# A change to a kernel

A Trainium2 kernel in raw Bass. Each change is traced through the code before it is run; then its result is given, and at the end why.

## The inputs

From the reference program:

~~~python
D_MODEL = 1024
BATCH = 1
SEQ = 512
DEPTH = 2
CHUNK = 64
N_MIXERS = 2
HEAD_DIM_GDN = 128
N_HEADS_GDN = D_MODEL // HEAD_DIM_GDN
GDN_DIM = N_HEADS_GDN * HEAD_DIM_GDN
CONV_K = 4
HEAD_DIM_FOX = 64
N_HEADS_FOX = D_MODEL // HEAD_DIM_FOX
FOX_DIM = N_HEADS_FOX * HEAD_DIM_FOX
Q_BLOCK = 128
N_GROUPS = 4
EXPERTS_PER_GROUP = 8
TOP_K = 2
D_EXPERT = D_MODEL // 4
EPS = 1e-6
kernel_name = 'hybrid_gdn_fox_hmoe_adaln'
_drawn_inputs = setup_inputs
def setup_inputs(seed: int = 0) -> dict:
    key = jax.random.key(seed)
    ks = jax.random.split(key, 24)
    nrm = lambda k, shape, s: jax.random.normal(k, shape, jnp.float32) * s
    n_a = (DEPTH + 1) // N_MIXERS
    n_b = DEPTH // N_MIXERS
    gdn_in = 4 * GDN_DIM + 2 * N_HEADS_GDN
    fox_in = 4 * FOX_DIM + N_HEADS_FOX
    dt = jnp.exp(jax.random.uniform(ks[7], (n_a, N_HEADS_GDN), jnp.float32,
                                    minval=math.log(1e-3), maxval=math.log(1e-1)))
    return {
        'x': nrm(ks[0], (BATCH, SEQ, D_MODEL), 1.0),
        'c': nrm(ks[1], (BATCH, D_MODEL), 1.0),
        'ada_w': nrm(ks[2], (DEPTH, D_MODEL, 6 * D_MODEL), 0.5 * D_MODEL ** -0.5),
        'ada_b': nrm(ks[3], (DEPTH, 6 * D_MODEL), 0.02),
        'gdn_w_in': nrm(ks[4], (n_a, D_MODEL, gdn_in), D_MODEL ** -0.5),
        'gdn_conv': nrm(ks[5], (n_a, CONV_K, 3 * GDN_DIM), CONV_K ** -0.5),
        'gdn_a_log': jnp.log(jax.random.uniform(ks[6], (n_a, N_HEADS_GDN), jnp.float32, minval=1.0, maxval=16.0)),
        'gdn_dt_bias': dt + jnp.log(-jnp.expm1(-dt)),
        'gdn_norm': 1.0 + nrm(ks[8], (n_a, HEAD_DIM_GDN), 0.02),
        'gdn_w_out': nrm(ks[9], (n_a, GDN_DIM, D_MODEL), GDN_DIM ** -0.5),
        'fox_w_in': nrm(ks[10], (n_b, D_MODEL, fox_in), D_MODEL ** -0.5),
        'fox_b_f': 3.0 + nrm(ks[11], (n_b, N_HEADS_FOX), 0.5),
        'fox_q_norm': 1.0 + nrm(ks[12], (n_b, HEAD_DIM_FOX), 0.02),
        'fox_k_norm': 1.0 + nrm(ks[13], (n_b, HEAD_DIM_FOX), 0.02),
        'fox_w_out': nrm(ks[14], (n_b, FOX_DIM, D_MODEL), FOX_DIM ** -0.5),
        'moe_w_group': nrm(ks[15], (DEPTH, D_MODEL, N_GROUPS), D_MODEL ** -0.5),
        'moe_b_group': nrm(ks[16], (DEPTH, N_GROUPS), 0.01),
        'moe_w_router': nrm(ks[17], (DEPTH, D_MODEL, N_GROUPS * EXPERTS_PER_GROUP), D_MODEL ** -0.5),
        'moe_b_router': nrm(ks[18], (DEPTH, N_GROUPS * EXPERTS_PER_GROUP), 0.01),
        'moe_w_gate_up': nrm(ks[19], (DEPTH, N_GROUPS, EXPERTS_PER_GROUP, D_MODEL, 2 * D_EXPERT), D_MODEL ** -0.5),
        'moe_w_down': nrm(ks[20], (DEPTH, N_GROUPS, EXPERTS_PER_GROUP, D_EXPERT, D_MODEL), D_EXPERT ** -0.5),
        'final_norm': 1.0 + nrm(ks[21], (D_MODEL,), 0.02),
    }
def setup_inputs(seed=0):
    import zlib
    import numpy as np
    out = dict(_drawn_inputs(seed))
    spreads = {}
    factors = {'gdn_norm': 6.449,
     'fox_b_f': 21.624,
     'fox_q_norm': 33.433,
     'fox_k_norm': 30.823,
     'moe_b_group': 30.096,
     'moe_b_router': 26.563,
     'final_norm': 7.515}
    for name, (base, spread) in spreads.items():
        noise = np.random.default_rng([zlib.crc32(name.encode()), seed]).standard_normal(out[name].shape)
        drawn = base * np.exp(spread * noise) if base else spread * noise
        out[name] = __import__('jax').numpy.asarray(drawn.astype(out[name].dtype))
    for name, factor in factors.items():
        out[name] = (out[name] * factor).astype(out[name].dtype)
    return out
~~~

## The kernel

This version passes the check below. Parts that the changes do not touch are left out, as marked.

~~~python
from contextlib import ExitStack
import numpy as np
import concourse.bass as bass
from concourse import mybir
F32 = mybir.dt.float32
F32R = mybir.dt.float32r
I32 = mybir.dt.int32
ALU = mybir.AluOpType
ACT = mybir.ActivationFunctionType
AX_X = mybir.AxisListType.X
P = 128
T, D = 512, 1024
NT, KD = T // P, D // P
H = 8
NG, EPG = 4, 8
NE = NG * EPG
DE = 256
CONV = 4
LEVELS = 7
# ... lines 20 to 27 left out
MIX_W = 16 * H // 2 + 16
C = 64
# ... lines 30 to 56 left out
ITEMS, RANK_AT, BASE, CAP = expert_plan()
NI, NP = len(ITEMS), len(RANK_AT)
ENDS = [max(s for s in range(NI) if p in ITEMS[s]) for p in range(NP)]
NO_ROW = 8192
GDN, FOX = 0, 1
def ds(i, n):
    return bass.ds(i, n)
class Link:
    def __init__(self, eng, sem, passed=None):
        self.eng, self.sem, self.base, self.k, self.passed = eng, sem, 0, 0, passed
# ... lines 67 to 83 left out
def build(nc, x, rows, ada_w, ada_b, gdn_w, gdn_ab, gdn_a_log, gdn_dt_bias, gdn_w_out,
          fox_w, fox_f, fox_b_f, fox_w_out, moe_rout_w, moe_rout_b, moe_w_gate_up, moe_w_down, final_norm, out):
    ctx = ExitStack()
    with ctx:
# ... lines 88 to 93 left out
        def sem(name):
            return ctx.enter_context(nc.semaphore(name))
        def sems(name, n):
            return [sem(f"{name}{i}") for i in range(n)]
        ada_rows = nc.dram_tensor("ada_rows", (12, 4, ADA_W), F32, kind="Internal").ap()
        ada_row = lambda i: ada_rows[i:i + 1].rearrange("a j c -> a (j c)")
# ... lines 100 to 104 left out
        X = sb("X", [P, NT, D])
        hT_at = sb_next()
        hT = sb("hT", [P, KD, T])
        wr_at = sb_next()
        Wr = sb("Wr", [P, 4, KD, 512])
# ... lines 110 to 113 left out
        Dr = sb("Dr", [P, 2, 2048])
        shift_scale = sb("shift_scale", [P, 2, D])
        shiftB, scaleB = shift_scale[:, 0, :], shift_scale[:, 1, :]
        gateB = sb("gateB", [P, D])
        ident = sb("ident", [P, P])
        ones = sb("ones", [P, P])
        upto = sb("upto", [P, P])
        before = sb("before", [P, P])
        halves = sb("halves", [P, P])
        negmask = sb("negmask", [P, LEVELS, P])
# ... lines 124 to 134 left out
        fW = sb("fW", [P, KD, 2 * H])
# ... lines 136 to 143 left out
        modc = sb("modc", [P, 2, KD])
        ss = sb("ss", [P, NT])
        rstd = sb("rstd", [P, NT])
# ... lines 147 to 150 left out
        AR = 33 * 512
        arena = sb("arena", [P, AR])
# ... lines 153 to 171 left out
        hrow = [cv(D) for _ in range(2)]
# ... lines 173 to 190 left out
        S = cv(P)
# ... lines 192 to 214 left out
        xgT = [cv(4, P) for _ in range(2)]
        sg = [cv(P) for _ in range(2)]
        ac = [cv(P) for _ in range(2)]
        acT = [cv(P) for _ in range(2)]
        yo = [cv(512) for _ in range(2)]
# ... lines 220 to 231 left out
        gm, gz, gp, m1, m2, e21, w1, w2 = (cv(NT) for _ in range(8))
# ... lines 233 to 255 left out
        nextra = cv(1, dt=I32)
        sidx = cv(4, 1, dt=I32)
# ... lines 258 to 265 stand in the diff
        small_in, small2_in = sem("small_in"), sem("small2_in")
        x_in = sem("x_in")
# ... lines 268 to 271 left out
        dve_link, act_link, pool_link = sem("dve_link"), sem("act_link"), sem("pool_link")
# ... lines 273 to 276 left out
        h_mod, ab_ps = sem("h_mod"), sem("ab_ps")
        ada_ps, ada_rowok = sem("ada_ps"), sem("ada_rowok")
        ada_out = sems("ada_out", 2)
        bc_in = sem("bc_in")
        gate_in = sem("gate_in")
        mix_w = sems("mix_w", 2)
# ... lines 283 to 286 left out
        n_rs, n_h, n_tr, n_ta, n_tb = sem("n_rs"), sem("n_h"), sem("n_tr"), sem("n_ta"), sem("n_tb")
# ... lines 288 to 294 left out
        decay_ps, decay_act, decay_dve = sem("decay_ps"), sem("decay_act"), sem("decay_dve")
# ... lines 296 to 299 left out
        v_ps, k_ps, kq_ps = sem("v_ps"), sem("k_ps"), sem("kq_ps")
        vb_ok, kd_ok, at_ok, qkt_ok, xt_ok = sem("vb_ok"), sem("kd_ok"), sem("at_ok"), sem("qkt_ok"), sem("xt_ok")
# ... lines 302 to 308 stand in the diff
        cum_out, cb_in, cbt_ok = sem("cum_out"), sem("cb_in"), sem("cbt_ok")
        sc_ps, sc_ok, pr_ok, pn_ok, pt_ps, pt_ok, pv_ps = (sem(n) for n in ("sc_ps", "sc_ok", "pr_ok", "pn_ok", "pt_ps", "pt_ok", "pv_ps"))
# ... lines 311 to 313 left out
        y_in = ada_first
        slots_ps = sem("slots_ps")
        fin_ok = sem("fin_ok")
        M = {n: sem(f"moe_{n}") for n in ("xt_ps", "xt", "gu_ps", "sg", "ac", "at_ps", "at", "dn_ps", "yo", "cp_g", "cp_s")}
        M["xg"] = sems("moe_xg", 4)
        M["y"] = sems("moe_y", 2)
        M["done"] = sem("moe_done")
        more_free = sem("more_free")
        more_pe, more_dve, more_act = sem("more_pe"), sem("more_dve"), sem("more_act")
        more_cp = sems("more_cp", 2)
        more_xg = [sems(f"more_xg{i}_", 2) for i in range(2)]
        more_up, more_down, more_y = sems("more_up", 2), sems("more_down", 2), sems("more_y", 2)
# ... lines 326 to 329 left out
        def _(sp):
            pairs = [0, 0]
            def load(dst, src, s, slow=False):
                sp.dma_start(dst, src, allow_slow_non_contiguous=slow).then_inc(s, 16)
# ... lines 334 to 337 left out
            def section_loads(w, h, slot, s):
                load(Wr[:, slot].rearrange("p k n -> p (k n)"), w[ds(h, 1)].rearrange("a p n -> p (a n)"), s)
# ... lines 340 to 357 left out
            def expert_load(i, e, slot):
                load(up_rows[slot], moe_w_gate_up[i, ds(e, 1)].rearrange("a p n -> p (a n)"), moe_w[slot])
# ... lines 360 to 381 left out
            def after_projection(layer):
                sp.wait_ge((proj_ps, fpj_ps)[layer], 4 * H)
                out_load((gdn_w_out, fox_w_out)[layer], 1, 1, mix_w[1])
                if layer == 0:
                    load(X[:], x.rearrange("a (n p) d -> p (a n) d", p=P), x_in)
# ... lines 387 to 393 stand in the diff
                out_load(gdn_w_out, 0, 0, mix_w[0])
            ada_loads(0, (0, 1))
# ... lines 396 to 403 left out
            def sublayer_rows(layer):
# ... lines 405 to 407 left out
                if layer == 1:
                    sp.wait_ge(wo_ok, WO)
                for j in range(2):
                    load(modq[:, layer, j, :], ada_row(layer * 6 + 3 + j)[0].rearrange("(k p) -> p k", p=P), modq_in, slow=True)
                load(gateB[:], ada_row(layer * 6 + 2)[0].partition_broadcast(P), gate_in)
                if layer == 0:
                    sp.wait_ge(ot_ok, H)
                else:
# ... lines 416 to 421 stand in the diff
                if i == 0:
                    sp.wait_ge(ada_part, ADA_PER_HEAD * ADA_HEADS)
# ... lines 424 to 439 stand in the diff
                    down_load(i, e, e)
                def expert_at(p):
                    return sp.value_load(order_i[0:1, RANK_AT[p]:RANK_AT[p] + 1], min_val=0, max_val=NE - 1)
                sp.wait_ge(idx_ok, 4 * i + 2)
                for s in range(NI):
                    for p in range(FIRST, NP):
                        if ENDS[p - SLOTS] == s:
                            e = expert_at(p)
                            sp.wait_ge(m["gu_ps"], B + s + 1)
                            expert_load(i, e, p % SLOTS)
                    for p in range(FIRST, NP):
                        if ENDS[p - SLOTS] == s - 1:
# ... lines 452 to 467 stand in the diff
                        up_more(es[u], u)
# ... lines 469 to 472 left out
                with sp.If(n_p > 1):
                    with sp.Fori(1, n_p) as j:
                        es = pair_of(j)
                        for u in range(2):
                            sp.wait_ge(more_pe, so_far(pairs, i, j) * 8 + (3 + u))
                            up_more(es[u], u)
                        for u in range(2):
                            sp.wait_ge(more_pe, so_far(pairs, i, j) * 8 + (6 + 2 * u))
                            down_more(es[u], u)
                with sp.Else():
                    sp.nop()
# ... lines 484 to 489 stand in the diff
                             y_in[n])
            sublayer_rows(0)
            experts(0)
# ... lines 493 to 505 stand in the diff
            def bias_rows(p):
                after(sp, cbt_ok, p * 2)
                load(cbS.rearrange("p a t -> p (a t)"),
                     cum_rows[ds(p * 2, 2), :].rearrange("a t -> (a t)").partition_broadcast(P), cb_in)
# ... lines 510 to 523 left out
            sp.wait_ge(M["dn_ps"], 2 * NI)
# ... lines 525 to 531 left out
        def _(pe):
            pairs = [0, 0]
            mm = nc.tensor.matmul
# ... lines 535 to 540 stand in the diff
                    hT_ready(phase, n - 2)
                for k in range(KD):
                    last = tr(PS[2 + 2 * (n % 2) + k // 4][:, (k % 4) * P:(k % 4) * P + P],
                              hrow[n % 2][:, k * P:k * P + P], ident[:])
                last.then_inc(n_tr, 1)
            def hT_ready(phase, n):
                pe.wait_ge(n_ta, 4 * phase + n + 1)
                pe.wait_ge(n_tb, 4 * phase + n + 1)
            def narrow(phase, tiles, w, width):
                for n in tiles:
                    hT_ready(phase, n)
                    if phase % 2 and n == 0:
                        pe.wait_ge(r_pos, 4 * (phase // 2) + 1)
                    for k in range(KD):
                        last = mm(PS[6][:, n * width:(n + 1) * width], tile(hT[:, k, :], n), w[:, k, :],
                                  start=(k == 0), stop=(k == KD - 1))
                return last
# ... lines 558 to 729 left out
            def step(s, slot):
                delta(s - 1, lambda a, b: project(s, slot, a, b), 1 - slot)
# ... lines 732 to 770 left out
            def experts(i):
# ... lines 772 to 789 left out
                def gate_up_parts(out_bank, rows_t, w):
                    for k in range(KD):
                        at = rows_t[:, k % 4, C * (k // 4):C * (k // 4) + C]
                        for g in range(2):
                            last = mm(out_bank[C * g:C * g + C, 0:DE], at, w[:, k, g * DE:g * DE + DE], start=(k == 0), stop=(k == KD - 1))
                    return last
                def down_parts(out_bank, act_t, w):
                    for k in range(2):
                        for g in range(2):
                            last = mm(out_bank[C * g:C * g + C, :], act_t[:, C * k:C * k + C],
                                      w[:, k * D + g * 512:k * D + g * 512 + 512], start=(k == 0), stop=(k == 1))
                    return last
# ... lines 802 to 866 left out
                pe.wait_ge(m["yo"], B + NI)
                if i == 0:
                    pe.sem_inc(more_pe, 8)
                with pe.If(n_p > 0):
                    with pe.Fori(0, n_p) as j:
                        jj = so_far(pairs, i, j)
                        for u in range(2):
# ... lines 874 to 898 stand in the diff
                for n in range(NT):
                    for a in range(n + 1):
                        last = mm(tile(PS[5], n)[0:w16, :], lf[:, a * w16:(a + 1) * w16], (upto if a == n else ones)[:],
                                  start=(a == 0), stop=(a == n))
                last.then_inc(decay_ps, 1)
            def project_pair(p, slot, a, b):
                for f in range(a, b):
                    m, k = f // KD, f % KD
                    if m == 0:
                        pe.wait_ge(w_lo_pool, p * KD + (2 * KD + k + 1))
                    if m == 0 and isinstance(p, int) and p == 0:
                        pe.wait_ge(h_lo, KD + k + 1)
                    if k == 0:
                        after(pe, fev, p * 4 + (m - 1))
                    last = mm3(PS[m % 2][:], Whi[:, slot * KD + k, m * P:m * P + P], Wlo[:, slot * KD + k, m * P:m * P + P],
                               hHi[:, k, :], hLo[:, k, :], k)
                    if k == KD - 1:
                        last.then_inc(fpj_ps, 1)
            def attend(p, fill):
# ... lines 918 to 936 left out
                for qt in range(NT):
# ... lines 938 to 956 left out
                    for n in range(qt + 1):
                        for a in range(2):
# ... lines 959 to 965 stand in the diff
            def pair_step(s, slot):
                attend(s - 1, lambda a, b: project_pair(s, slot, a, b))
# ... lines 968 to 975 left out
        def _(act):
            pairs = [0, 0]
            A = nc.scalar.activation
            link = Link(act, act_link)
            eps_ap, one_ap = eps_c[:, 0:1], eps_c[:, 1:2]
            def cp(dst, src):
                return nc.scalar.copy(dst, src)
            def log_exp_tables():
                nc.scalar.preload_act_table_set("natural_log_exp_and_others")
            def rsqrt(dst, src, scale, bias, tmp=None):
# ... lines 986 to 995 stand in the diff
            def h_parts(phase):
                act.wait_ge(n_h, 4 * phase + NT)
                if phase:
                    act.wait_ge(x_out, 16 * NT)
                act.wait_ge(n_tb, 4 * phase + NT)
                act.wait_ge(n_ta, 4 * phase + NT)
                for k in range(KD):
                    cp(hHi[:, k, :], hT[:, k, :]).then_inc(h_hi, 1)
            def rstd_tile(phase, n):
                link(A(sq_junk, X[:, n, :], ACT.Square, accum_out=ss[:, n:n + 1]))
# ... lines 1006 to 1030 stand in the diff
            act.wait_ge(small_in, 16 * 4)
            act.wait_ge(cols_ok, 2)
            A(cact[:], cols[:, 96:104], ACT.Silu).then_inc(act_setup, 1)
# ... lines 1034 to 1040 left out
            act.wait_ge(mix_w[0], 16)
            weights_hi(0, range(KD))
            act.wait_ge(n_h, NT)
            for k in range(KD):
                act.wait_ge(h_mod, k + 1)
                cp(hHi[:, k, :], hT[:, k, :]).then_inc(h_hi, 1)
            act.wait_ge(small2_in, 16 * 6)
            link(A(nega[:], nega[:], ACT.Exp))
            nc.scalar.mul(nega[:], nega[:], -1.0).then_inc(act_setup, 1)
# ... lines 1050 to 1064 left out
            def delta(d, s, take, par, w_n=None):
                act.wait_ge(k_ps, d + 1)
                for n in range(NT):
                    ins = A(aT[:, n * P:n * P + P], PS[3][:, n * P:n * P + P], ACT.Square, accum_out=ssk[:, n:n + 1])
# ... lines 1069 to 1126 left out
            def step(s, slot, w_n=None):
                delta(s - 1, s, lambda m: take_product(s, m), (slot + 1) % 2, w_n)
# ... lines 1129 to 1146 left out
            def experts(i):
                m = M
                B = i * NI
# ... lines 1150 to 1152 left out
                A(e21, e21, ACT.Exp).then_inc(r_e, 1)
                def silu(e, u):
                    act.wait_ge(m["gu_ps"], e + (B + 1))
                    if not isinstance(e, int) or e >= 2:
                        act.wait_ge(m["ac"], e + (B - 1))
                    A(sg[u], PS[u][:, 0:P], ACT.Silu).then_inc(m["sg"], 1)
                def act_turned(e, u):
                    act.wait_ge(m["at_ps"], e + (B + 1))
# ... lines 1161 to 1197 stand in the diff
                        for u in range(2):
                            act.wait_ge(more_pe, jj * 8 + (11 + u))
                            A(sg[u], PS[u][:, 0:P], ACT.Silu).then_inc(more_act, 1)
# ... lines 1201 to 1210 stand in the diff
                log_exp_tables()
            experts(0)
# ... lines 1213 to 1216 left out
            A(tf2, tf2, ACT.Ln, bias=one_ap).then_inc(decay_act, 1)
            def take_pair(p, m):
                act.wait_ge(fpj_ps, p * 4 + (m + 1))
                if m < 2:
# ... lines 1221 to 1223 left out
                    ins = cp(qkr[m], PS[m][:])
                elif m == 2:
                    after(act, vt_ps, p)
                    ins = cp(vT, PS[0][:])
                else:
                    after(act, sgt_ok, p)
                    ins = A(eg, PS[1][:], ACT.Exp, scale=-1.0)
# ... lines 1231 to 1282 left out
        def _(dve):
            pairs = [0, 0]
            TT, TS, STT = nc.vector.tensor_tensor, nc.vector.tensor_scalar, nc.vector.scalar_tensor_tensor
# ... lines 1286 to 1295 left out
            TS(negtri[:], upto[:], -1.0, -NEG, ALU.add, ALU.mult)
            for l in range(LEVELS):
                link(TS(xl, xi, l, None, ALU.logical_shift_right))
                link(TS(xf, xl, 1.0, -1.0, ALU.is_equal, ALU.mult))
# ... lines 1300 to 1306 stand in the diff
                if n >= 2:
                    if phase % 2:
                        dve.wait_ge(hr_out[n % 2], 16 * (2 * (phase // 2) + n // 2))
                    else:
                        dve.wait_ge(n_tr, 4 * phase + n - 1)
                link(STT(out=hrow[n % 2], in0=X[:, n, :], scalar=rstd[:, n:n + 1], in1=scaleB, op0=ALU.mult, op1=ALU.mult))
# ... lines 1313 to 1318 stand in the diff
                if n >= 2:
                    dve.wait_ge(n_tr, n - 1)
                TS(hrow[n % 2], X[:, n, :], rstd[:, n:n + 1], None, ALU.mult).then_inc(n_h, 1)
# ... lines 1322 to 1331 left out
            link(TS(of_k(modc[:, 1, :]), made[:, 1], 1.0, None, ALU.add))
            dve.wait_ge(n_ta, NT)
            for k in range(KD):
                TS(hT[:, k, :], hT[:, k, :], modc[:, 1, k:k + 1], modc[:, 0, k:k + 1], ALU.mult, ALU.add).then_inc(h_mod, 1)
# ... lines 1336 to 1343 stand in the diff
            dve.wait_ge(ab_ps, KD)
            dve.wait_ge(small2_in, 16 * 6)
# ... lines 1346 to 1356 left out
            dve.wait_ge(decay_ps, 1)
# ... lines 1358 to 1361 left out
            TS(nbeg, nbeg, -1.0, None, ALU.mult).then_inc(decay_dve, 1)
# ... lines 1363 to 1365 left out
            def conv(s, m, taps_now=range(CONV)):
                src = cin[m % 2]
                for j in taps_now:
# ... lines 1369 to 1373 left out
                    else:
                        ins = STT(out=qkv[m], in0=src[:, j:j + T], scalar=tap, in1=qkv[m], op0=ALU.mult, op1=ALU.add)
# ... lines 1376 to 1379 left out
            def exponents(d):
                dve.wait_ge(gb_ps, d + 1)
                for n in range(NT):
                    cs = slice(n * P, n * P + P)
                    ins = STT(out=dT[:, cs], in0=PS[2][:, cs], scalar=gc[:, ds(d * NT + n, 1)], in1=negtri[:],
# ... lines 1385 to 1394 left out
            def delta(d, s, par, split=True):
# ... lines 1396 to 1402 left out
                for n in range(NT):
                    cs = slice(n * P, n * P + P)
                    ins = STT(out=aT[:, cs], in0=product(n, 1), scalar=bj[:, n:n + 1], in1=dT[:, cs], op0=ALU.mult, op1=ALU.mult)
# ... lines 1406 to 1409 left out
                for n in range(NT):
                    cs = slice(n * P, n * P + P)
                    ins = STT(out=qkT[:, cs], in0=product(n, 0), scalar=rk[:, n:n + 1], in1=dT[:, cs], op0=ALU.mult, op1=ALU.mult)
# ... lines 1413 to 1467 left out
            def out_projection(layer):
                phase = 2 * layer + 1
                dve.wait_ge(modq_in, 32 * (layer + 1))
                link(TS(modq[:, layer, 1, :], modq[:, layer, 1, :], 1.0, None, ALU.add))
                dve.wait_ge(slots_ps, 4 * layer + 1)
                TT(routB[:, layer, :], routB[:, layer, :], PS[3][:, 0:NG + NE], ALU.add)
                for k in range(KD):
# ... lines 1475 to 1481 stand in the diff
                    dve.wait_ge(wo_ps, layer * 2 * NT + u + 1)
                    if u > 0:
                        dve.wait_ge(wo_ok, layer * WO + u)
                    link(TT(ymul, PS[u % 2][:], gateB[:, cs], ALU.mult))
                    TT(X[:, n, cs], X[:, n, cs], ymul, ALU.add).then_inc(wo_ok, 1)
# ... lines 1487 to 1496 left out
            def route(i):
# ... lines 1498 to 1501 left out
                for n in range(NT):
                    ins = STT(out=lg[:, n, :], in0=PS[6][:, n * (NG + NE):(n + 1) * (NG + NE)], scalar=rstd[:, n:n + 1], in1=routB[:, i, :],
# ... lines 1504 to 1642 left out
            def experts(i):
                m = M
                B = i * NI
                def rows(e, u):
                    dve.wait_ge(m["xt_ps"], e + (B + 1))
                    if not isinstance(e, int) or e >= 2:
                        dve.wait_ge(m["gu_ps"], e + (B - 1))
                    cpv(xgT[u].rearrange("p k j -> p (k j)"), PS[2 + u][:]).then_inc(m["xt"], 1)
                def product(e, u):
                    dve.wait_ge(m["sg"], e + (B + 1))
# ... lines 1653 to 1662 stand in the diff
                step(0, 0)
                item_rows()
                step(1, 1)
                place_in(FIRST, NI, 4 * i + 2)
# ... lines 1667 to 1672 stand in the diff
                more_places()
                step(5, 1)
# ... lines 1675 to 1678 left out
                step(7, 3)
                slot_table(4 * i + 4, NI, NI + MORE)
                step(8, 0)
# ... lines 1682 to 1693 stand in the diff
                        for u in range(2):
# ... lines 1695 to 1727 stand in the diff
            out_projection(0)
# ... lines 1729 to 1735 stand in the diff
            link(TS(tf2, tf1, -1.0, None, ALU.mult))
# ... lines 1737 to 1743 stand in the diff
                STT(out=qh, in0=qkr[0], scalar=cols[:, 105:106], in1=sqr[0], op0=ALU.mult, op1=ALU.mult).then_inc(qkh_ok, 1)
                dve.wait_ge(fr_ok, p * 2 + 2)
                STT(out=kh, in0=qkr[1], scalar=cols[:, 106:107], in1=sqr[1], op0=ALU.mult, op1=ALU.mult).then_inc(qkh_ok, 1)
                for qt in range(NT):
                    w = (qt + 1) * P
                    for a in range(2):
# ... lines 1750 to 1754 left out
                        dve.sem_inc(dve_passed, 1)
# ... lines 1756 to 1758 left out
                        TS(nmx[:, u:u + 1], mx[:, u:u + 1], -1.0, None, ALU.mult).then_inc(sc_ok, 1)
# ... lines 1760 to 1780 left out
        def _(pool):
# ... lines 1782 to 1846 left out
            def experts(i):
# ... lines 1848 to 1918 left out
                with pool.If(n_p > 0):
                    with pool.Fori(0, n_p) as j:
                        jj = so_far(pairs, i, j)
                        for u in range(2):
                            pool.wait_ge(more_pe, jj * 8 + (9 + u))
# ... lines 1924 to 1927 left out
                            gather(u, more_xg[i][u])
# ... lines 1929 to 1935 stand in the diff
                            pool.wait_ge(more_y[u], jj * 16 + 16)
                        pool.sem_inc(more_free, 1)
                    for u in range(2):
# ... lines 1939 to 1946 stand in the diff
            for e in range(FIRST):
                g.memset(firsts[:, e:e + 1], float((FIRST - e) * 2 * T * NE))
                g.memset(jump[:, e:e + 1], float(C * (NI - 2 - e)))
            for r in range(NE):
                g.memset(plan[:, 0, r:r + 1], float(BASE[r]))
                ins = g.memset(plan[:, 1, r:r + 1], float(CAP[r]))
            ins.then_inc(consts, 1)
# ... lines 1954 to 1974 left out
def laid_out(a):
# ... lines 1976 to 1978 left out
    rows = np.zeros((P, P), np.float32)
    rows[0:CONV * 24] = a["gdn_conv"].reshape(CONV * 24, P)
    rows[96:104] = a["c"].reshape(KD, P)
    rows[104] = a["gdn_norm"][0]
# ... lines 1983 to 2022 left out
~~~

## The check

Each version is built for the chip and then run in the instruction-level simulator with its race detector on. The run must end, and the outputs must be finite and agree with the reference within bounds. A version can fail by a data race, a semaphore race, a deadlock, NaN or inf, wrong values, a read of memory that it has not written, or a refusal by the build. The simulator fills memory that was never written with NaN and refuses most reads of bytes that still belong to an earlier tile.

## Change 1, to the kernel above

~~~diff
--- before.py
+++ after.py
@@ -258,8 +258,10 @@
         gidx_i = cv(4, 1, dt=I32)
         hT_rows = hT[:].rearrange("p k t -> p (k t)")
         down_w = [Dr[:, 0, :], Dr[:, 1, :], hT_rows[:, 0:2048], hT_rows[:, 2048:4096], shift_scale[:].rearrange("p s d -> p (s d)")]
-        up_rows = [Wr[:, u].rearrange("p k n -> p (k n)") for u in (2, 3, 0, 1)] + [arena[:, 0:KD * T]]
+        up_rows = [arena[:, 0:KD * T] if u is None else Wr[:, u].rearrange("p k n -> p (k n)") for u in (3, 1, None, 0, 2)]
+        more_rows = [arena[:, 0:KD * T], hT_rows]
         up_w = [w.rearrange("p (k n) -> p k n", k=KD) for w in up_rows]
+        gate_halves = gateB[:, 0:512]
         Y = [arena[:, a:a + NT * D].rearrange("p (n d) -> p n d", n=NT) for a in (0, 8 * D)]
         PS = [ctx.enter_context(nc.psum_tensor(f"PS{i}", [P, 512], F32)) for i in range(8)]
         consts = sem("consts")
@@ -302,7 +304,7 @@
         nt_ok, x1_ps, x1_ok, p_ps, p_ok, lv_ps, lv_ok = (sem(n) for n in ("nt_ok", "x1_ps", "x1_ok", "p_ps", "p_ok", "lv_ps", "lv_ok"))
         wt_ps, wt_ok, vn_ps, vn_ok, s_ps, s_ok = (sem(n) for n in ("wt_ps", "wt_ok", "vn_ps", "vn_ok", "s_ps", "s_ok"))
         o_ps, osq_ok, osum_ok, sso_ps, ro_ok, ot_ok = (sem(n) for n in ("o_ps", "osq_ok", "osum_ok", "sso_ps", "ro_ok", "ot_ok"))
-        wo_ps, wo_ok, y1_ok = sem("wo_ps"), sem("wo_ok"), sem("y1_ok")
+        wo_ps, wo_ok, modc_in = sem("wo_ps"), sem("wo_ok"), sem("modc_in")
         fpj_ps, fev = sem("fpj_ps"), sem("fev")
         fs_ps, fr_ok, qkh_ok = sem("fs_ps"), sem("fr_ok"), sem("qkh_ok")
         vt_ps, vs_ok, sgt_ok = sem("vt_ps"), sem("vs_ok"), sem("sgt_ok")
@@ -387,7 +389,7 @@
                 else:
                     sp.wait_ge(x_out, 16 * NT)
                     load(X[:], x_rows.rearrange("(n p) d -> p n d", p=P), x_in)
-                for e in range(2):
+                for e in (0, 4):
                     expert_load(layer, e, e)
             def first_out_load():
                 sp.wait_ge(proj_ps, 4 * 7)
@@ -416,6 +418,9 @@
                     sp.wait_ge(n_h, 12)
                 load(shiftB, ada_row(layer * 6 + 3)[0].partition_broadcast(P), bc_in)
                 load(scaleB, ada_row(layer * 6 + 4)[0].partition_broadcast(P), bc_in)
+                if layer == 0:
+                    for j in range(2):
+                        load(modc[:, j, :], ada_row(6 + j)[0].rearrange("(k p) -> p k", p=P), modc_in, slow=True)
             def experts(i):
                 m = M
                 B = i * NI
@@ -424,16 +429,17 @@
                 for e in range(2):
                     down_load(i, e, e)
                 sp.wait_ge(wo_ps, i * 2 * NT + NT)
-                expert_load(i, 2, 2)
+                expert_load(i, 3, 3)
                 for n in range(NT):
                     sp.wait_ge(n_h, 4 * (2 * i + 1) + n + 1)
                     load(h_rows[i][n * P:n * P + P, :], hrow[n % 2], hr_out[n % 2])
                     if n == 1:
                         sp.wait_ge(wo_ps, (i + 1) * 2 * NT)
-                        expert_load(i, 3, 3)
-                        expert_load(i, 4, 4)
+                        expert_load(i, 1, 1)
+                        expert_load(i, 2, 2)
                 sp.wait_ge(wo_ok, i * WO + 2 * NT)
-                load(gateB[:], ada_row(i * 6 + 5)[0].partition_broadcast(P), gate_in)
+                for g in range(2):
+                    load(gate_halves[C * g:C * g + C, :], ada_row(i * 6 + 5)[0, 512 * g:512 * g + 512].partition_broadcast(C), gate_in)
                 sp.wait_ge(r_ps, i + 1)
                 down_load(i, 4, 4)
                 for e in range(2, 4):
@@ -452,16 +458,20 @@
                             e = expert_at(p)
                             sp.wait_ge(m["dn_ps"], B + s)
                             down_load(i, e, p % SLOTS)
+                if i == 0:
+                    for p in range(2):
+                        sp.wait_ge(m["gu_ps"], max(ENDS[q] for q in ((28, 29), (30, 31))[p]) + 1)
+                        section_loads(fox_w, p, p, mix_w[p])
                 sp.wait_ge(idx_ok, 4 * i + 4)
                 n_p = sp.value_load(nextra[0:1, 0:1], min_val=0, max_val=PAIRS)
                 pairs[i] = n_p
                 def pair_of(j):
                     return [sp.value_load(item_i[0:1, ds(j * 2 + u, 1)], min_val=0, max_val=NE - 1) for u in range(2)]
                 def up_more(e, u):
-                    load(Wr[:, 2 + u].rearrange("p k n -> p (k n)"), moe_w_gate_up[i, ds(e, 1)].rearrange("a p n -> p (a n)"), more_up[u])
+                    load(more_rows[u], moe_w_gate_up[i, ds(e, 1)].rearrange("a p n -> p (a n)"), more_up[u])
                 def down_more(e, u):
-                    load(Wr[:, u, 0:4].rearrange("p k n -> p (k n)"), moe_w_down[i, ds(e, 1)].rearrange("a p n -> p (a n)"), more_down[u])
-                sp.wait_ge(m["gu_ps"], B + NI)
+                    load(Dr[:, u, :], moe_w_down[i, ds(e, 1)].rearrange("a p n -> p (a n)"), more_down[u])
+                sp.wait_ge(m["dn_ps"], B + NI)
                 with sp.If(n_p > 0):
                     es = pair_of(0)
                     for u in range(2):
@@ -484,6 +494,8 @@
                 sp.nop()
             def combine_load(i):
                 sp.wait_ge(M["done"], i + 1)
+                for u in range(2):
+                    sp.wait_ge(M["y"][u], 8 * NI * (i + 1))
                 for n in range(NT):
                     for k in range(2):
                         load(Y[k][:, n, :], y_rows[i][2 * (k * T + n * P):2 * (k * T + n * P + P), :].rearrange("(p h) c -> p (h c)", h=2),
@@ -493,13 +505,8 @@
             def pair_load(p, slot, n):
                 after(sp, fpj_ps, n * 4)
                 section_loads(fox_w, p, slot, mix_w[slot])
-            sp.wait_ge(M["dn_ps"], NI)
-            load(shiftB, ada_row(1 * 6 + 0)[0].partition_broadcast(P), bc_in)
-            load(scaleB, ada_row(1 * 6 + 1)[0].partition_broadcast(P), bc_in)
             sp.wait_ge(more_pe, so_far(pairs, 0, pairs[0]) * 8 + 8)
             combine_load(0)
-            pair_load(0, 0, 0)
-            pair_load(1, 1, 0)
             for n in range(NT):
                 sp.wait_ge(wo_ok, 2 * NT + n + 1)
                 load(x_rows[n * P:n * P + P, :], X[:, n, :], x_out)
@@ -535,6 +542,9 @@
             tr = nc.tensor.transpose
             def tile(ap, n):
                 return ap[:, n * P:n * P + P]
+            def busy(products):
+                for _ in range(products):
+                    mm(PS[7][:], ident[:], negmask[:, 0:4, :].rearrange("p l j -> p (l j)"), start=True, stop=True)
             def norm_transposes(phase, n):
                 pe.wait_ge(n_h, 4 * phase + n + 1)
                 if n >= 2:
@@ -874,25 +884,27 @@
                             pe.wait_ge(more_xg[i][u], j * 16 + 16)
                             turn_rows(xg[u], 2 + u).then_inc(more_pe, 1)
                         for u in range(2):
-                            pe.wait_ge(more_dve, jj * 4 + (u + 1))
+                            pe.wait_ge(more_dve, jj * 6 + (u + 1))
                             pe.wait_ge(more_up[u], jj * 16 + 16)
-                            gate_up_parts(PS[u], xgT[u], Wr[:, 2 + u]).then_inc(more_pe, 1)
+                            gate_up_parts(PS[u], xgT[u], more_rows[u].rearrange("p (k n) -> p k n", k=KD)).then_inc(more_pe, 1)
                         for u in range(2):
-                            pe.wait_ge(more_dve, jj * 4 + (u + 3))
+                            pe.wait_ge(more_dve, jj * 6 + (u + 3))
                             tr(tile(PS[4], 0), ac[u], ident[:]).then_inc(more_pe, 1)
-                            pe.wait_ge(more_act, jj * 6 + (9 + 2 * u))
+                            pe.wait_ge(more_act, jj * 4 + (7 + u))
                             pe.wait_ge(more_down[u], jj * 16 + 16)
-                            down_parts(PS[6 + u], acT[u], Wr[:, u, 0:4].rearrange("p k n -> p (k n)")).then_inc(more_pe, 1)
+                            down_parts(PS[6 + u], acT[u], Dr[:, u, :]).then_inc(more_pe, 1)
                 with pe.Else():
                     pe.nop()
                 pe.nop()
             out_projection(0, mix_w, ot_ok, H)
             experts(0)
+            pe.wait_ge(y_in[0], 32 * 2)
+            busy(3)
             for n in range(NT):
                 norm_transposes(2, n)
-                if n > 0:
-                    narrow(2, [n - 1], fW, 2 * H)
-            narrow(2, [NT - 1], fW, 2 * H).then_inc(decay_ps, 1)
+                if n < NT - 1:
+                    busy(1)
+                    narrow(2, [n], fW, 2 * H)
             def gate_sums():
                 pe.wait_ge(decay_dve, 6)
                 w16 = 2 * H
@@ -959,7 +971,14 @@
                             last = mm(tile(PS[6], qt)[64 * a:64 * a + 64, :], vS[:, n, 64 * a:64 * a + 64], tile(pT[a], n),
                                       start=(n == 0), stop=(n == qt))
                     last.then_inc(pv_ps, 1)
-            project_pair(0, 0, 0, 2 * KD)
+            hT_ready(2, NT - 1)
+            for k in range(KD + 2):
+                if k < KD:
+                    mm(PS[6][:, (NT - 1) * 2 * H:NT * 2 * H], tile(hT[:, k, :], NT - 1), fW[:, k, :],
+                       start=(k == 0), stop=(k == KD - 1)).then_inc(ab_ps, 1)
+                if k >= 2:
+                    project_pair(0, 0, k - 2, k - 1)
+            project_pair(0, 0, KD, 2 * KD)
             gate_sums()
             project_pair(0, 0, 2 * KD, 4 * KD)
             pe.wait_ge(decay_dve, 7)
@@ -986,10 +1005,6 @@
                 tmp = dst if tmp is None else tmp
                 link(A(tmp, src, ACT.Ln, bias=eps_ap[0:dst.shape[0]], scale=scale))
                 return A(dst, tmp, ACT.Exp, bias=bias, scale=-0.5)
-            def scaled_rows(phase, n):
-                i = phase // 2 - 1
-                act.wait_ge(y_in[n], 32 * (i + 2))
-                nc.scalar.mul(Y[0][:, n, :], Y[0][:, n, :], w1[:, n:n + 1]).then_inc(y1_ok, 1)
             def weights_hi(slot, pieces):
                 for k in pieces:
                     cp(Whi[:, slot * KD + k, :], Wr[:, slot, k, :]).then_inc(w_hi, 1)
@@ -1006,25 +1021,24 @@
                 rsqrt(rstd[:, n:n + 1], ss[:, n:n + 1], 1.0 / D, 0.0, ss[:, n:n + 1]).then_inc(n_rs, 1)
             def norm(phase):
                 for n in range(NT):
-                    if phase in (2, 4):
-                        if n == 0:
-                            scaled_rows(phase, 0)
-                        if n < NT - 1:
-                            scaled_rows(phase, n + 1)
                     act.wait_ge(wo_ok, (phase - 1) // 2 * WO + (NT if phase % 2 else 2 * NT) + n + 1)
                     if phase % 2 and n == NT - 1:
                         take_tile(phase, n - 1)
                     rstd_tile(phase, n)
-                    if phase == 2 and n > 0:
-                        if n == 1:
-                            act.wait_ge(mix_w[0], MIX_W + 16)
-                        weights_hi(0, range(3 * n - 3, min(3 * n, KD)))
+                    if phase == 2:
+                        nc.scalar.mul(hrow[n % 2], X[:, n, :], rstd[:, n:n + 1]).then_inc(n_h, 1)
                     if 0 < n and phase < 4 and not (phase % 2 and n == NT - 1):
                         take_tile(phase, n - 1)
                 if phase < 4:
                     take_tile(phase, NT - 1)
             def take_tile(phase, n):
                 act.wait_ge(n_tr, 4 * phase + n + 1)
+                if phase == 2:
+                    for k in range(4):
+                        ins = A(hT[:, k, n * P:n * P + P], PS[2 + 2 * (n % 2)][:, k * P:k * P + P], ACT.Identity,
+                                bias=modc[:, 0, k:k + 1], scale=modc[:, 1, k:k + 1])
+                    ins.then_inc(n_ta, 1)
+                    return
                 cp(hT[:, 0:4, n * P:n * P + P], PS[2 + 2 * (n % 2)][:].rearrange("p (k j) -> p k j", k=4)).then_inc(n_ta, 1)
             nc.scalar.preload_act_table(ACT.Silu)
             act.wait_ge(consts, 4)
@@ -1161,37 +1175,28 @@
                     if not isinstance(e, int) or e >= 2:
                         act.wait_ge(m["dn_ps"], e + (B - 1))
                     cp(acT[u], PS[4][:, 0:P]).then_inc(m["at"], 1)
-                def result(e, u, y_n):
-                    act.wait_ge(m["dn_ps"], e + (B + 1))
-                    if y_n is not None:
-                        act.wait_ge(m["y"][u], y_n + 8 * B)
-                    cp(yo[u], PS[6 + u][:]).then_inc(m["yo"], 1)
-                def step(e, q, y_n):
+                def step(e, q):
                     silu(e, q % 2)
                     if not isinstance(e, int) or e >= 1:
                         act_turned(e - 1, (q + 1) % 2)
-                        result(e - 1, (q + 1) % 2, y_n)
-                def y_free(e):
-                    n = (e - 1) // 2
-                    return 16 * n if n > 0 else None
                 for e in range(0, 5):
-                    step(e, e % 4, y_free(e) if e else None)
+                    step(e, e % 4)
                 with act.Fori(0, 7) as j:
                     for q in range(4):
                         e0 = 5 + q
-                        step(j * 4 + e0, e0 % 4, (j * 2 + (e0 - 1) // 2) * 16)
+                        step(j * 4 + e0, e0 % 4)
                 for e in range(33, NI):
-                    step(e, e % 4, y_free(e))
+                    step(e, e % 4)
                 act_turned(NI - 1, 1)
-                result(NI - 1, 1, 16 * (NI // 2 - 1))
                 log_exp_tables()
+                if i == 0:
+                    act.wait_ge(mix_w[0], MIX_W + 16)
+                    weights_hi(0, range(KD))
                 act.wait_ge(idx_ok, 4 * i + 4)
                 n_p = act.value_load(nextra[0:1, 0:1], min_val=0, max_val=PAIRS)
                 pairs[i] = n_p
                 if i == 0:
-                    act.sem_inc(more_act, 6)
-                for u in range(2):
-                    act.wait_ge(m["y"][u], 8 * B + 16 * (NI // 2))
+                    act.sem_inc(more_act, 4)
                 with act.If(n_p > 0):
                     with act.Fori(0, n_p) as j:
                         jj = so_far(pairs, i, j)
@@ -1201,10 +1206,6 @@
                         for u in range(2):
                             act.wait_ge(more_pe, jj * 8 + (13 + 2 * u))
                             cp(acT[u], PS[4][:, 0:P]).then_inc(more_act, 1)
-                            act.wait_ge(more_pe, jj * 8 + (14 + 2 * u))
-                            if u == 0:
-                                act.wait_ge(more_free, jj + 1)
-                            cp(yo[u], PS[6 + u][:]).then_inc(more_act, 1)
                 with act.Else():
                     act.nop()
                 act.nop()
@@ -1300,7 +1301,7 @@
                 link(TT(negmask[:, l, :], xf, before[:], ALU.mult))
             dve.wait_ge(cols_ok, 2)
             def scale_one(phase):
-                dve.wait_ge(bc_in, 32 * phase)
+                dve.wait_ge(bc_in, 32 * ((phase + 1) // 2))
                 link(TS(scaleB, scaleB, 1.0, None, ALU.add))
             def h_tile(phase, n):
                 dve.wait_ge(n_rs, 4 * phase + n + 1)
@@ -1313,6 +1314,12 @@
                 TT(hrow[n % 2], hrow[n % 2], shiftB, ALU.add).then_inc(n_h, 1)
             def take_tile(phase, n):
                 dve.wait_ge(n_tr, 4 * phase + n + 1)
+                if phase == 2:
+                    for k in range(4):
+                        ins = TS(hT[:, 4 + k, n * P:n * P + P], PS[3 + 2 * (n % 2)][:, k * P:k * P + P],
+                                 modc[:, 1, 4 + k:5 + k], modc[:, 0, 4 + k:5 + k], ALU.mult, ALU.add)
+                    ins.then_inc(n_tb, 1)
+                    return
                 cpv(hT[:, 4:8, n * P:n * P + P], PS[3 + 2 * (n % 2)][:].rearrange("p (k j) -> p k j", k=4)).then_inc(n_tb, 1)
             for n in range(NT):
                 dve.wait_ge(n_rs, n + 1)
@@ -1336,8 +1343,7 @@
             def h_parts(phase):
                 for k in range(KD):
                     dve.wait_ge(h_hi, phase // 2 * KD + k + 1)
-                    if phase == 0:
-                        dve.wait_ge(ab_ps, k + 1)
+                    dve.wait_ge(ab_ps, phase // 2 * KD + k + 1)
                     TT(hLo[:, k, :], hT[:, k, :], hHi[:, k, :], ALU.subtract).then_inc(h_lo, 1)
             hn = lambda ap: ap.rearrange("p (h n) -> p n h", h=H)
             h_parts(0)
@@ -1475,7 +1481,7 @@
                     ins = TS(routW[:, layer, k, :], routW[:, layer, k, :], modq[:, layer, 1, k:k + 1], None, ALU.mult)
                 ins.then_inc(r_pos, 1)
                 dve.wait_ge(x_in, 16 * (layer + 2))
-                dve.wait_ge(gate_in, 16 * (2 * layer + 1))
+                dve.wait_ge(gate_in, 48 * layer + 16)
                 for u in range(2 * NT):
                     nh, n = u // NT, u % NT
                     cs = slice(nh * 512, nh * 512 + 512)
@@ -1653,10 +1659,20 @@
                     if not isinstance(e, int) or e >= 2:
                         dve.wait_ge(m["at_ps"], e + (B - 1))
                     TT(ac[u], sg[u], PS[u][:, P:2 * P], ALU.mult).then_inc(m["ac"], 1)
-                def step(e, q, more=True):
+                def result(e, u, y_n):
+                    dve.wait_ge(m["dn_ps"], e + (B + 1))
+                    if y_n is not None:
+                        dve.wait_ge(m["y"][u], y_n + 8 * B)
+                    TT(yo[u], PS[6 + u][:], gate_halves, ALU.mult).then_inc(m["yo"], 1)
+                def y_free(e):
+                    return 16 * (e // 2) if e > 1 else None
+                def step(e, q, more=True, y_n=None):
                     product(e, q % 2)
-                    if more and (not isinstance(e, int) or e >= 1):
-                        rows(e + 1, (q + 1) % 2)
+                    if not isinstance(e, int) or e >= 1:
+                        if more:
+                            rows(e + 1, (q + 1) % 2)
+                        result(e - 1, (q + 1) % 2, y_free(e - 1) if isinstance(e, int) else y_n)
+                dve.wait_ge(gate_in, 48 * i + 48)
                 rows(0, 0)
                 plan_of_rows()
                 rows(1, 1)
@@ -1667,6 +1683,7 @@
                 product(2, 0)
                 slot_table(4 * i + 3, FIRST, NI)
                 rows(3, 1)
+                result(1, 1, None)
                 step(3, 3)
                 rows_over()
                 step(4, 0)
@@ -1682,12 +1699,15 @@
                 with dve.Fori(0, 6) as j:
                     for q in range(4):
                         e0 = 9 + q
-                        step(j * 4 + e0, e0 % 4)
+                        step(j * 4 + e0, e0 % 4, y_n=(j * 2 + (e0 - 1) // 2) * 16)
                 for e in range(33, NI):
                     step(e, e % 4, more=(e < NI - 1))
+                result(NI - 1, 1, y_free(NI - 1))
                 dve.wait_ge(idx_ok, 4 * i + 4)
                 n_p = dve.value_load(nextra[0:1, 0:1], min_val=0, max_val=PAIRS)
                 pairs[i] = n_p
+                for u in range(2):
+                    dve.wait_ge(m["y"][u], 8 * B + 16 * (NI // 2))
                 with dve.If(n_p > 0):
                     with dve.Fori(0, n_p) as j:
                         jj = so_far(pairs, i, j)
@@ -1695,33 +1715,33 @@
                             dve.wait_ge(more_pe, jj * 8 + (9 + u))
                             cpv(xgT[u].rearrange("p k j -> p (k j)"), PS[2 + u][:]).then_inc(more_dve, 1)
                         for u in range(2):
-                            dve.wait_ge(more_act, jj * 6 + (7 + u))
+                            dve.wait_ge(more_act, jj * 4 + (5 + u))
                             TT(ac[u], sg[u], PS[u][:, P:2 * P], ALU.mult).then_inc(more_dve, 1)
+                        for u in range(2):
+                            dve.wait_ge(more_pe, jj * 8 + (14 + 2 * u))
+                            if u == 0:
+                                dve.wait_ge(more_free, jj + 1)
+                            TT(yo[u], PS[6 + u][:], gate_halves, ALU.mult).then_inc(more_dve, 1)
                 with dve.Else():
                     dve.nop()
                 dve.nop()
             def combine(i):
                 phase = 2 * i + 2
-                dve.wait_ge(gate_in, 16 * (2 * i + 2))
                 if phase < 4:
-                    scale_one(phase)
+                    dve.wait_ge(modc_in, 32)
+                    link(TS(modc[:, 1, :], modc[:, 1, :], 1.0, None, ALU.add))
                 else:
-                    dve.wait_ge(bc_in, 3 * 32 + 16)
+                    dve.wait_ge(bc_in, 2 * 32 + 16)
                 for n in range(NT):
-                    dve.wait_ge(y1_ok, NT * i + n + 1)
-                    link(STT(out=Y[1][:, n, :], in0=Y[1][:, n, :], scalar=w2[:, n:n + 1], in1=Y[0][:, n, :], op0=ALU.mult, op1=ALU.add))
-                    link(TT(Y[1][:, n, :], Y[1][:, n, :], gateB[:], ALU.mult))
-                    TT(X[:, n, :], X[:, n, :], Y[1][:, n, :], ALU.add).then_inc(wo_ok, 1)
+                    dve.wait_ge(y_in[n], 32 * (i + 2))
+                    link(STT(out=X[:, n, :], in0=Y[0][:, n, :], scalar=w1[:, n:n + 1], in1=X[:, n, :], op0=ALU.mult, op1=ALU.add))
+                    STT(out=X[:, n, :], in0=Y[1][:, n, :], scalar=w2[:, n:n + 1], in1=X[:, n, :], op0=ALU.mult, op1=ALU.add).then_inc(wo_ok, 1)
                     if n > 0:
                         finish_tile(phase, n - 1)
                 finish_tile(phase, NT - 1)
-                if phase < 4:
-                    take_tile(phase, NT - 1)
             def finish_tile(phase, n):
                 if phase < 4:
-                    h_tile(phase, n)
-                    if n > 0:
-                        take_tile(phase, n - 1)
+                    take_tile(phase, n)
                 else:
                     dve.wait_ge(n_rs, 4 * phase + n + 1)
                     STT(out=X[:, n, :], in0=X[:, n, :], scalar=rstd[:, n:n + 1], in1=shiftB, op0=ALU.mult, op1=ALU.mult).then_inc(fin_ok, 1)
@@ -1729,7 +1749,6 @@
             route(0)
             experts(0)
             combine(0)
-            dve.wait_ge(decay_ps, 2)
             h_parts(2)
             link(TT(tf1.rearrange("p (n c) -> p n c", n=NT), PS[6][:, 0:NT * 2 * H].rearrange("p (n c) -> p n c", n=NT),
                     bfb[:].unsqueeze(1).to_broadcast([P, NT, 2 * H]), ALU.add))
@@ -1737,7 +1756,7 @@
             TT(tf2, tf2, tf1, ALU.min).then_inc(decay_dve, 1)
             dve.wait_ge(decay_act, 3)
             STT(out=lf, in0=tf1, scalar=0.0, in1=tf2, op0=ALU.min, op1=ALU.subtract).then_inc(decay_dve, 1)
-            dve.wait_ge(decay_ps, 3)
+            dve.wait_ge(decay_ps, 2)
             TS(cumn[0:2 * H, :], PS[5][0:2 * H, :], -1.0, None, ALU.mult).then_inc(decay_dve, 1)
             def attend(p):
                 dve.wait_ge(fr_ok, p * 2 + 1)
@@ -1929,7 +1948,7 @@
                         for u in range(2):
                             scatter_more(j, u)
                             pool.wait_ge(more_cp[i], j * 4 + (u + 5))
-                            pool.wait_ge(more_act, jj * 6 + (10 + 2 * u))
+                            pool.wait_ge(more_dve, jj * 6 + (5 + u))
                             passed()
                             scatter(u, 2 + u, more_y[u])
                         for u in range(2):
@@ -1939,8 +1958,6 @@
                         pool.wait_ge(more_xg[i][u], n_p * 16 + 16)
                 with pool.Else():
                     pool.nop()
-                for u in range(2):
-                    pool.wait_ge(m["y"][u], 8 * B + 16 * (NI // 2))
                 pool.sem_inc(m["done"], 1)
             g.memset(plan[:, 2, :], 0.0)
             g.memset(firsts[:, FIRST:], 0.0)
~~~

### Trace

1. The diff in order:
 - Views: `up_rows` is remapped to Wr3, Wr1, arena, Wr0, Wr2. `more_rows` and `gate_halves` are new.
 - `y1_ok` goes and `modc_in` comes.
 - SP: early loads become (0, 4), later ones 3, then 1 and 2. `modc` is reloaded. The gate is loaded as two halves. Fox sections are loaded inside `experts(0)`. The extra pairs use `more_rows` and `Dr`. `combine_load` waits on `M["y"]`. Two `bc_in` loads go.
 - PE: `busy` writes PS[7]. The narrow product of phase 2 is split, with its last tile incrementing `ab_ps`. The `more_*` counts change.
 - ACT: `scaled_rows` and `result` go. Phase 2 writes `hrow` by `nc.scalar.mul` and applies `modc` in `take_tile`. `weights_hi` moves.
 - DVE: `result` multiplies by the gate, `combine` adds straight into X, and `take_tile` of phase 2 applies `modc`. The `bc_in`, `gate_in` and `decay_ps` counts change.
 - Pool: it waits on `more_dve`, and its final `m["y"]` waits go.

2. Weight slots. `after_projection` puts the second out-projection half in Wr1, and the first is in Wr0. The early expert loads 0 and 4 go to Wr3 and Wr2. Slot 3 (Wr0) follows `wo_ps` at NT, when the first half is used up. Slots 1 (Wr1) and 2 (arena) follow 2*NT. Those waits match the remap.

3. Could the fox sections overwrite live expert weights? The names 28..31 and the five-entry `up_rows` imply five slots. Position 28 has slot 3 = Wr0, and position 31 has slot 1 = Wr1. Section 0 waits for the ends of 28 and 29, and section 1 for those of 30 and 31. Each covers the last reader of its Wr part. The extra pairs no longer use Wr, and their first loads wait for `dn_ps` at B+NI, after the last readers of the arena part, hT and Dr.

4. Counts of the gate and row loads. `gate_in` in layer 0: 16 for the out projection, then two halves give 48. In layer 1: 64 and 96. The waits are 48*0+16 = 16, 48*0+48 = 48, 48+16 = 64 and 48+48 = 96. `bc_in`: 32 for phase 1, 64 for phase 3, 80 for the final norm. The waits give 32*((1+1)//2) = 32, 32*2 = 64 and 2*32+16 = 80. They agree.

5. Counts of the extra pairs. ACT increments 4 per trip after a base of 4: silu reaches 5 and 6, which DVE awaits, and `acT` reaches 7 and 8, which PE awaits as 7+u. DVE increments 6 per trip: xgT 1 and 2, ac 3 and 4, yo 5 and 6. PE awaits 1+u and 3+u, Pool 5+u. The second trip adds 4 and 6, matching `jj * 4` and `jj * 6`.

6. Does reuse of `yo` hold? `result(e)` for e = 2 waits 16 on `m["y"][0]`, for e = 33 it waits 16*16 = 256. In the loop, e = 9 handles result 8, with (9-1)//2*16 = 64 = 16*(8//2). The last scatters are awaited by DVE before the extra pairs and by SP before `combine_load`, at 8*NI*(i+1), which replaces Pool's waits.

7. PSUM of phase 2. `busy` writes PS[7] after `y_in[0]`, and that load follows `M["done"]` and the scatters of yo, so the DVE reads of PS[7] are over. Tile 3 of the narrow product lies in PS[6]; DVE reads it after `h_parts(2)`, which waits `ab_ps` at 8+k+1, up to 16. PE's piece k-2 needs `h_lo` at 8+k-1, which needs `h_hi` at 8+k-1, from ACT's copies in `h_parts(2)`, and `ab_ps` at 8+k-1, already incremented. There is no cycle. `decay_ps` is 1 in layer 0 and 2 after `gate_sums`, as awaited.

8. Is reuse of `hrow` by ACT ordered? At n = 0 it writes `hrow[0]`, at n = 1 `hrow[1]`, then `take_tile(2, 0)` waits `n_tr` at 9. At n = 2 `hrow[0]` is therefore already transposed. At n = 3, `take_tile(2, 1)` has waited for 10. The write-after-read side closes.

9. The read side of the same added instruction. For phase 2, n = 0, the ACT stream is:
 - `act.wait_ge(wo_ok, ...)`
 - `link(A(sq_junk, X[:, n, :], ACT.Square, accum_out=ss[:, n:n + 1]))`
 - in `rsqrt`: `link(A(tmp, src, ACT.Ln, ...))`, then `A(dst, tmp, ACT.Exp, bias=bias, scale=-0.5)` with `.then_inc(n_rs, 1)`, where dst is `rstd[:, 0:1]`
 - `nc.scalar.mul(hrow[n % 2], X[:, n, :], rstd[:, n:n + 1]).then_inc(n_h, 1)`

 Does anything order the write of `rstd[:, n]` before the mul's read? The Exp carries only the `n_rs` increment and is not wrapped in `link`. No `act.wait_ge(n_rs, ...)` lies between. `take_tile` comes after the mul, and at n = 0 is not called in that trip. At n = 1 and n = 3 the shape is the same: wait on `wo_ok`, Square, Ln, Exp, mul.

10. Does queue order on ACT close it? The page "VectorE: DVE Perf Modes" of the Trainium skill reports that a same-engine read-after-write is not safe without a semaphore, and names a ScalarE accumulator output read stale as the next op's `scale`. Here a one-column result is the next op's per-partition scale, the same pattern. The kernel elsewhere closes this kind: `link(A(nega[:], nega[:], ACT.Exp))` stands before the mul of `nega`. Before the change, `rstd` of phase 2 was read by DVE in `h_tile`, after `dve.wait_ge(n_rs, 4 * phase + n + 1)`. That wait went with the call to `h_tile`, and none replaced it on ACT. The access stays unordered on all four tiles.

11. Remaining places. `modc` is reloaded in `sublayer_rows(0)` after `ot_ok` at H, long after phase 0 read it. DVE waits `modc_in` at 32 and links the +1. ACT reads `modc` in `take_tile(2, 0)` only after `n_tr` 9 and `wo_ok` for tile 1; that `wo_ok` increment comes from DVE behind the linked +1, so it is ordered. In `combine`, the first STT is linked and the second increments `wo_ok`. Operands are legal: the new `result` has one PSUM input and one SBUF input.

12. Weighing. Slots, counts and banks close. The unordered Exp to mul pair on `rstd` stands in the straight-line code of phase 2 and depends on no routing outcome. The race detector should report it before any output is compared, though the values may also be stale. The forecast is a data race on `rstd` within ScalarE.

Verdict before the run: it fails with a data race (chance of passing: 7 in 100).

### Result

The version failed with a data race.

~~~text
RaceCondition: Single-core race (core 0)
READ(rstd) without proper synchronization with prior op WRITE(rstd) which is Activation instruction #472, but this READ is only synchronized with Activation instructions through #471.
Prior Instruction I-9666 : ACT Activation wait:S[act_link]>=48 out=[dt.float32@rstd_set:[[4, 128], [1, 1]]] in=[dt.float32@ss_set:[[4, 128], [1, 1]], 0, -0.5, 0] func=ActivationFunctionType.Exp  update:S[n_rs]++1
Current Instruction I-9667 : ACT Activation out=[dt.float32@arena_set+4096:[[16896, 128], [1, 1024]]] in=[dt.float32@X_set:[[4096, 128], [1, 1024]], 0, dt.float32@rstd_set:[[4, 128], [1, 1]], 0] func=ActivationFunctionType.Identity  update:S[n_h]++1
~~~

## Trying a fix

Step 9 found it. The prior I-9666 is the `Exp` writing `rstd` and incrementing `n_rs`; I-9667 is the added `nc.scalar.mul`, ordered only through Activation #471, not #472. ACT needs the `n_rs` wait for that tile, immediately before the mul.

~~~diff
--- before.py
+++ after.py
@@ -1027,4 +1027,5 @@
                     rstd_tile(phase, n)
                     if phase == 2:
+                        act.wait_ge(n_rs, 4 * phase + n + 1)
                         nc.scalar.mul(hrow[n % 2], X[:, n, :], rstd[:, n:n + 1]).then_inc(n_h, 1)
                     if 0 < n and phase < 4 and not (phase % 2 and n == NT - 1):
~~~

Each norm phase adds four to `n_rs`, so phase 2 reaches 9 to 12, exactly what the four waits ask. The awaited increment comes from the preceding `Exp` on ACT, so no cycle arises, and later increments follow the wait. Other reads of `modc` and `hrow` are ordered by `n_tr` and `wo_ok`. The remaining risk is a second fault after the first stop, likely around the early `weights_hi` or in left-out Pool lines. Chance of passing: 80 in 100.

The patched version passed the check.

The pass confirms that the wait closes the race on `rstd` and that the race had hidden no second fault in this check; the patched version was not run on a chip. It is a cure: it orders the mul behind the `Exp`, whose result it needs, and takes back no line of the change. The sentence of the try on `modc` and `hrow` was too short: PE's reads of `hrow` also rest on `n_h`, and DVE's reads of `modc` on `modc_in` and the linked add.

## Why change 1 failed

The rule is that issue order on ScalarE or VectorE does not make a result visible to the next instruction: the reader has to be ordered behind the producer's completion, by a wait on its increment or on that of a later compute instruction, directly or through another engine, or by an explicit drain. Its first half, that issue order does not suffice, comes from the message and from the Trainium skill's page "VectorE: DVE Perf Modes". Before the change, DVE's `n_rs` wait in `h_tile` protected the read that this one replaces.

The skill's case, measured on trn2, is a ScalarE accumulator output used as the next op's `scale` and read stale. A plain `Exp` result is a close relative, so a chip would likely be harmed too (not run).

The trace in hindsight. The forecast was right. Step 9 decided it by looking between producer and reader for a wait, and step 10 by refusing queue order as a substitute. Step 3 leaned on left-out lines, since the slot count and the expert plan are only partly printed. Step 10's "the same pattern" stretches slightly from an accumulator output to an `Exp` output; the message bears it out for the checker.

To carry over. When a read of a result moves onto the engine that produces it, check that a wait or an explicit drain on that engine orders the read behind the producer's completion, directly or through another engine, because the old consumer's cross-engine wait does not move with it.
